# A change to a kernel

A Trainium2 kernel in raw Bass. Each change is traced through the code before it is run; then its result is given, and at the end why.

## The inputs

From the reference program:

~~~python
D_MODEL = 1024
BATCH = 1
SEQ = 4096
DEPTH = 1
CHUNK = 64
GLA_WIDTH = D_MODEL // 2
GLA_HEADS = 4
GLA_DV = GLA_WIDTH // GLA_HEADS
GLA_DK = GLA_DV // 2
GLA_KW = GLA_HEADS * GLA_DK
GLA_LOWRANK = 16
GLA_GATE_NORM = 16.0
HG_WIDTH = D_MODEL // 2
HG_EXPAND = 128
HG_HEADS = HG_WIDTH // HG_EXPAND
HG_DK = HG_EXPAND
HG_DV = HG_WIDTH // HG_HEADS
IN_WIDTHS = [GLA_KW, GLA_KW, GLA_WIDTH, GLA_WIDTH, GLA_LOWRANK,
             HG_WIDTH, HG_WIDTH, HG_WIDTH, HG_WIDTH, 2 * D_MODEL]
IN_TOTAL = int(sum(IN_WIDTHS))
IN_SPLITS = [int(s) for s in np.cumsum(IN_WIDTHS)[:-1]]
EPS = 1e-6
LB_FLOOR = 1e-30
kernel_name = "hybrid_gla_hgrn2_chunk_causal_adaln"
_drawn_inputs = setup_inputs
def setup_inputs(seed: int = 0) -> dict:
    key = jax.random.key(seed)
    ks = jax.random.split(key, 16)
    D = D_MODEL
    nrm = jax.random.normal
    f32 = jnp.float32
    return {
        "x": nrm(ks[0], (BATCH, SEQ, D), f32),
        "c": nrm(ks[1], (BATCH, D), f32),
        "norm_w": 1.0 + 0.02 * nrm(ks[2], (DEPTH, D), f32),
        "ada_w": nrm(ks[3], (DEPTH, D, 3 * D), f32) * D ** -0.5,
        "ada_b": 0.02 * nrm(ks[4], (DEPTH, 3 * D), f32),
        "w_in": nrm(ks[5], (DEPTH, D, IN_TOTAL), f32) * D ** -0.5,
        "gla_wa2": nrm(ks[6], (DEPTH, GLA_LOWRANK, GLA_KW), f32) * GLA_LOWRANK ** -0.5,
        "gla_ba": 0.1 * nrm(ks[7], (DEPTH, GLA_KW), f32),
        "gla_norm_w": 1.0 + 0.02 * nrm(ks[8], (DEPTH, GLA_DV), f32),
        "hgrn_gamma": nrm(ks[9], (DEPTH, HG_WIDTH), f32),
        "hgrn_norm_w": 1.0 + 0.02 * nrm(ks[10], (DEPTH, HG_DV), f32),
        "merge_b": 0.02 * nrm(ks[11], (DEPTH, 2 * D), f32),
        "w_up_gla": nrm(ks[12], (DEPTH, GLA_WIDTH, D), f32) * GLA_WIDTH ** -0.5,
        "w_up_hgrn": nrm(ks[13], (DEPTH, HG_WIDTH, D), f32) * HG_WIDTH ** -0.5,
        "w_out": nrm(ks[14], (DEPTH, D, D), f32) * D ** -0.5,
        "final_norm_w": 1.0 + 0.02 * nrm(ks[15], (D,), f32),
    }
def setup_inputs(seed=0):
    import zlib
    import numpy as np
    out = dict(_drawn_inputs(seed))
    spreads = {}
    factors = {'norm_w': 4.44,
     'gla_ba': 2.875,
     'gla_norm_w': 8.0,
     'hgrn_norm_w': 8.0,
     'merge_b': 8.0,
     'final_norm_w': 2.846}
    for name, (base, spread) in spreads.items():
        noise = np.random.default_rng([zlib.crc32(name.encode()), seed]).standard_normal(out[name].shape)
        drawn = base * np.exp(spread * noise) if base else spread * noise
        out[name] = __import__('jax').numpy.asarray(drawn.astype(out[name].dtype))
    for name, factor in factors.items():
        out[name] = (out[name] * factor).astype(out[name].dtype)
    return out
~~~

## The kernel

This version passes the check below. Parts that the changes do not touch are left out, as marked.

~~~python
import concourse.bass as bass
from concourse import mybir
from contextlib import ExitStack
P = 128
D = 1024
KT = D // P
T = 512
NT = T // P
CHUNK = 64
NC_BLK = T // CHUNK
LR = 16
GKW = 256
GW = GKW + LR
HEADS = 4
EPS = 1e-6
RAW, RING = 4, 3
SLOT_W = 4 * GW
F0, GK0, I0, GV0, GQ0, HQ0, GZ0, HZ0, MG0 = 0, 4, 6, 10, 14, 16, 20, 24, 28
MG_SLOT, UP_SLOT, _s = {}, {}, MG0
for _j in range(KT):
    for _g in range(2):
        MG_SLOT[_s] = (_j, _g)
# ... lines 23 to 29 left out
SLOTS = OUT0 + 8
UP_AT = {j: s for s, j in UP_SLOT.items()}
MG_AT = {v: s for s, v in MG_SLOT.items()}
STEP_AT = [GZ0 + i for i in range(8)]
OG_AT = [24, 24, 25, 26, 28, 28, 29, 29]
OT_AT = [28, 28, 28, 28, 29, 29, 30, 30]
XSQ_AT = [42, 42, 45, 46]
XR_AT = 48
XN_AT = [49, 51, 53, 56]
assert SLOTS == 60 and SLOTS % RAW == 0 and SLOTS % RING == 0
ADA_DVE = [5, 5, 6, 6, 3, 6]
ACT_LINKS, DVE_LINKS = 14, 23
def slot_width(s):
    return SLOT_W if GK0 <= s < I0 else 1024
class Signal:
    def __init__(self, sem, per, head=0):
        self.sem, self.per, self.head = sem, per, head
    def at(self, b, n):
        return b * self.per + (self.head + n)
def build(nc, x, xt, mod_in, cols, rows, w_stream, ada, out):
    fp32, f32r = mybir.dt.float32, mybir.dt.float32r
    ALU, ACT, AX = mybir.AluOpType, mybir.ActivationFunctionType, mybir.AxisListType
    NB = x.shape[0] // T
    ctx = ExitStack()
    with ctx:
        base = nc.sbuf_base
        top = [(base + 31) // 32 * 32]
        def sb(name, shape, dt, at=None):
            size = 4
            for n in shape[1:]:
                size *= n
            if at is None:
                at = top[0]
                top[0] = (at + size + 31) // 32 * 32
            return nc.alloc_sbuf_tensor_at(name, shape, dt, offset=at)
        def here():
            return top[0]
        def sem(name):
            return ctx.enter_context(nc.semaphore(name))
        def signal(name, per, head=0):
            return Signal(sem(name), per, head)
        h_at = here()
# ... lines 72 to 76 left out
        o_at = here()
# ... lines 78 to 81 left out
        pk = sb("pk", [P, NT, 512], fp32, at=o_at + 16384)
        y_g = sb("y_g", [P, NT, GKW], fp32, at=o_at + 24576)
        t3 = sb("t3", [P, NT, GKW], fp32, at=o_at + 28672)
        lf_lo = sb("lf_lo", [P, NT, 512], f32r, at=o_at)
        lf_hi = sb("lf_hi", [P, NT, 512], f32r, at=o_at + 8192)
        la_lo = sb("la_lo", [P, NT, GKW], f32r, at=o_at + 24576)
        la_hi = sb("la_hi", [P, NT, GKW], f32r, at=o_at + 28672)
        m_at = here()
        m_hi = sb("m_hi", [P, KT, T], f32r)
        m_lo = sb("m_lo", [P, KT, T], f32r)
        kdec_h = sb("kdec_h", [P, NT, 512], fp32, at=m_at)
        v_h = sb("v_h", [P, NT, 512], fp32, at=m_at + 8192)
        v_g = sb("v_g", [P, NT, 512], fp32, at=m_at + 16384)
        gk = sb("gk", [P, NT, GKW], fp32, at=m_at + 24576)
        ada_w = [sb(f"ada_w{n}", [P, KT, 512], fp32, at=at)
                 for n, at in enumerate((o_at, o_at + 16384, h_at + 16384, m_at + 16384))]
        mod_row = sb("mod_row", [P, 2 * D], fp32, at=m_at)
        gate_b = sb("gate_b", [P, D], fp32, at=m_at + 8192)
        q_at = here()
        q_h = sb("q_h", [P, HEADS, T], fp32)
        xn = sb("xn", [P, 2, D], fp32, at=q_at)
        xf = sb("xf", [P, 2, 2, T], fp32, at=q_at)
        q_g = sb("q_g", [P, 2, T], fp32)
        oraw_at = here()
# ... lines 106 to 113 left out
        kexp = sb("kexp", [P, NT, GKW], fp32, at=gates_at + 4096)
        h_tmp_at = here()
        h_tmp = sb("h_tmp", [P, KT, P], fp32)
        a_rows = sb("a_rows", [NC_BLK, 768], fp32, at=h_tmp_at)
        row_bc = sb("row_bc", [P, 4, 512], fp32)
        c1, c2, c3 = row_bc[:, 0, :], row_bc[:, 1, :], row_bc[:, 2, :]
        ba_bc = row_bc[:, 3, 0:GKW]
        gate_bc = sb("gate_bc", [P, D], fp32)
        fnw_bc = sb("fnw_bc", [P, D], fp32)
        ident = sb("ident", [P, P], fp32)
        tri = sb("tri", [P, 2, P], f32r)
        ind = sb("ind", [P, 2, NT, NC_BLK], f32r)
        masks = sb("masks", [P, 2, P + NT * NC_BLK], fp32, at=h_at)
        wa2 = sb("wa2", [P, GKW], fp32)
        lr = sb("lr", [P, NT, 32], fp32)
        n_cols = cols.shape[1]
        col = sb("col", [P, n_cols], fp32)
        cT, norm_w, merge_b, nw = col[:, 0:8], col[:, 8:16], col[:, 16:32], col[:, 32:34]
        ada_b = col[:, 34:50]
        a_col = sb("a_col", [P, KT], fp32)
        s_col = sb("s_col", [P, 2 * KT], fp32)
        small = sb("small", [P, 8], fp32)
# ... lines 136 to 146 left out
        def bank(name):
            return ctx.enter_context(nc.psum_tensor(name, [P, 512], fp32))
        A = [bank(f"A{i}") for i in range(4)]
        F = [bank(f"F{i}") for i in range(2)]
        R = [bank(f"R{i}") for i in range(2)]
        O_BANK = {4: F[0], 5: F[1], 6: F[1], 7: R[0]}
        Y_BANK = [F[0], F[1], R[0], R[1]]
        OT_BANK = A + R + A[0:2]
# ... lines 155 to 178 left out
        f_act = signal("f_act", 2)
        f_dve = signal("f_dve", 1)
        log_f_ready, lf_hi_done, lf_split = (signal("log_f_ready", 1), signal("lf_hi_done", 1),
                                             signal("lf_split", 1))
        grev_h_done, grev_h_used = signal("grev_h_done", 4), signal("grev_h_used", 4)
        kexp_h = signal("kexp_h", 1)
        kdec_h_ready = signal("kdec_h_ready", 1)
        grev_g_done, kexp_g = signal("grev_g_done", 1), signal("kexp_g", 2)
        kdec_g_ready = signal("kdec_g_ready", 1)
        gend_done, a_rows_ready = signal("gend_done", 1), signal("a_rows_ready", 2)
        aT_done, a_ready = signal("aT_done", 1), signal("a_ready", 1)
        dS_done, S_ready = signal("dS_done", 8), signal("S_ready", 8)
        o_done, o_copied = signal("o_done", 8), signal("o_copied", 8)
        o_sq, ssq_done = signal("o_sq", 8), signal("ssq_done", 8)
        rstd_ready = signal("rstd_ready", 8)
        o_scaled, og_ready = signal("o_scaled", 8), signal("og_ready", 8)
        oT_done = signal("oT_done", 8)
        o_hi_done, o_split = signal("o_hi_done", 8), signal("o_split", 8)
        xn_in = [signal(f"xn_in{r}", 32, -32) for r in range(2)]
# ... lines 198 to 218 left out
        def wait_tile(eng, b, group, t, s):
            if t < 3:
                eng.wait_ge(a_done.sem, a_done.at(b, 3 * group + t + 1))
            else:
                eng.wait_ge(slot_done.sem, slot_done.at(b, s + 1))
        def pair(j, first):
            return gates[:, j - 2, :, :] if first and j >= 2 else xf[:, j % 2, :, :]
        block = ctx.enter_context(nc.Block())
        @block.sync
        def _(sp):
            def load_w(s):
                r = s % RAW
                sp.dma_start(w_raw[:, r, 0:slot_width(s)],
                             w_stream[s, :, 0:slot_width(s)]).then_inc(raw_in[r].sem, 16)
            def load_x(nb, t):
                sp.dma_start(xn[:, t % 2, :],
                             x[bass.ds(nb * T + t * P, P), :]).then_inc(xn_in[t % 2].sem, 16)
            def load_first_x(t):
                sp.dma_start(xy[:, t, :], x[t * P:(t + 1) * P, :]).then_inc(first_x_in[t], 16)
            def load_pair(nb, j, first=False):
                sp.dma_start(pair(j, first), xt[bass.ds(nb * P, P), j * 2 * T:(j + 1) * 2 * T]
                             .rearrange("p (k n) -> p k n", k=2)).then_inc(
                                 first_xf_in[j] if first else xf_in[j % 2].sem, 16)
            def load_ada(n):
                for half in range(2):
                    ks = slice(4 * half, 4 * half + 4)
                    sp.dma_start(ada_w[n % 4][:, ks, :], ada[n, :, half * 2048:(half + 1) * 2048]
                                 .rearrange("p (k n) -> p k n", k=4)).then_inc(ada_in[n % 4][half], 16)
            def load_row(dst, at, signals=const_in):
                sp.dma_start(dst, rows[0:1, at:at + dst.shape[1]].partition_broadcast(P)
                             .rearrange("p a n -> p (a n)")).then_inc(signals, 16)
# ... lines 250 to 302 left out
        def _(pool):
            links = [0]
            def link(ins):
                links[0] += 1
                ins.then_inc(pool_link, 1)
                pool.wait_ge(pool_link, links[0])
            link(nc.gpsimd.memset(ident[:, :], 0.0))
            link(nc.gpsimd.affine_select(out=ident[:, :], in_=ident[:, :], compare_op=ALU.not_equal, fill=1.0,
                                         base=0, pattern=[[-1, P]], channel_multiplier=1))
            for v, val in ((0, 1.0), (1, 1.0 / 16.0)):
                link(nc.gpsimd.memset(masks[:, v, 0:P], val))
                link(nc.gpsimd.affine_select(out=masks[:, v, 0:P], in_=masks[:, v, 0:P], compare_op=ALU.is_gt,
                                             fill=0.0, base=0, pattern=[[-1, P]], channel_multiplier=1))
                link(nc.gpsimd.memset(masks[CHUNK:P, v, 0:CHUNK], 0.0))
                link(nc.gpsimd.memset(masks[:, v, P:P + NT * NC_BLK], 0.0))
                for t in range(NT):
                    for c in range(2):
                        at = P + t * NC_BLK + 2 * t + c
                        link(nc.gpsimd.memset(masks[c * CHUNK:(c + 1) * CHUNK, v, at:at + 1], val))
                link(nc.gpsimd.tensor_copy(tri[:, v, :], masks[:, v, 0:P]))
                link(nc.gpsimd.tensor_copy(ind[:, v, :, :].rearrange("p t c -> p (t c)"),
                                           masks[:, v, P:P + NT * NC_BLK]))
            link(nc.gpsimd.memset(mhalf[:, :], -0.5))
            link(nc.gpsimd.memset(eps_t[:, :], EPS))
            link(nc.gpsimd.memset(S_h[:, :, :, :], 0.0))
            link(nc.gpsimd.memset(lr[:, :, :], 0.0))
            nc.gpsimd.memset(S_g[:, :, :, :], 0.0).then_inc(consts, 1)
            pw = [0]
            def inverse_root(dst, src, ready):
                k = dst.shape[1]
                nc.gpsimd.tensor_tensor(dst, src, eps_t[:, 0:k], ALU.add).then_inc(pool_pow, 1)
                pw[0] += 1
                pool.wait_ge(pool_pow, pow_base(pw[0]))
                nc.gpsimd.tensor_tensor(dst, dst, mhalf[:, 0:k], ALU.pow).then_inc(ready.sem, 1)
            pow_base = lambda n: n
            def x_tile(nb, t):
                pool.wait_ge(x_sq.sem, x_sq.at(nb, t + 1))
                inverse_root(x_rs[:, t:t + 1], x_ss[:, t:t + 1], x_rstd)
# ... lines 341 to 343 left out
            PER = 8 + 2 * NT
# ... lines 345 to 362 left out
        def _(act):
            AF = nc.scalar.activation
            link_at = [None, 0, 0]
            def link(ins):
                link_at[1] += 1
                ins.then_inc(act_link, 1)
                act.wait_ge(act_link, link_at[0] * ACT_LINKS + (link_at[2] + link_at[1])
                            if link_at[0] is not None else link_at[1])
            def split_hi(b, s):
                act.wait_ge(raw_in[s % RAW].sem, raw_in[s % RAW].at(b, (s // RAW + 1) * 16))
                n = slot_width(s)
                AF(w_hi[:, s % RING, 0:n], w_raw[:, s % RAW, 0:n], ACT.Copy).then_inc(w_hi_done.sem, 1)
            def x_square(nb, t, first=False):
                if first:
                    act.wait_ge(first_x_in[t], 16)
                else:
                    act.wait_ge(xn_in[t % 2].sem, xn_in[t % 2].at(nb, (t // 2 + 1) * 16))
                if t:
                    act.wait_ge(x_sq.sem, x_sq.at(nb, t))
                link(AF(h_tmp[:, :, :].rearrange("p a n -> p (a n)"), xy[:, t, :] if first else xn[:, t % 2, :],
                        ACT.Square, scale=D ** -0.5, accum_out=x_ss[:, t:t + 1]))
                nc.scalar.activation(small[:, 0:1], x_ss[:, t:t + 1], ACT.Copy).then_inc(x_sq.sem, 1)
            def h_high(nb, j, first=False):
                act.wait_ge(x_scaled.sem, x_scaled.at(nb, j + 1))
                for kk in range(2):
                    k = 2 * j + kk
                    last = AF(h_hi[:, k, :], pair(j, first)[:, kk, :], ACT.Identity, bias=s_col[:, k:k + 1])
                last.then_inc(h_hi_done.sem, 1)
            act.wait_ge(col_in, 16)
            AF(c_act[:, :], cT, ACT.Sigmoid).then_inc(act_pre, 1)
            act.wait_ge(dve_pre, 1)
            AF(c2, c2, ACT.Exp).then_inc(act_pre, 1)
            for n in range(4):
                if n == 2:
# ... lines 397 to 412 left out
            def softplus_abs(buf, signals):
                link(AF(buf, buf, ACT.Abs))
                link(AF(buf, buf, ACT.Exp, scale=-1.0))
                AF(buf, buf, ACT.Ln, bias=1.0).then_inc(signals.sem, 1)
            flat = lambda t: t[:, :, :].rearrange("p t n -> p (t n)")
            def body(b, last):
                link_at[0], link_at[1] = b, 0
                for s in range(SLOTS):
# ... lines 421 to 424 left out
                    if s == GK0 + 1:
                        for t in range(NT):
                            wait_tile(act, b, 1, t, s)
                            AF(lr[:, t, 0:LR], A[t][:, GKW:GW], ACT.Copy)
                            AF(gk[:, t, :], A[t][:, 0:GKW], ACT.Copy).then_inc(gk_copied.sem, 1)
                    if s == I0 + 3:
                        for t in range(NT):
# ... lines 432 to 453 left out
                    if GQ0 <= s < HQ0:
                        n = s - GQ0
                        AF(q_g[:, n, :], F[n % 2][:, :], ACT.Copy, scale=0.125).then_inc(gq_used.sem, 1)
                    if HQ0 <= s < GZ0:
                        n = s - HQ0
# ... lines 459 to 488 left out
                    if s == 12:
                        act.wait_ge(log_f_ready.sem, log_f_ready.at(b, 1))
                        AF(flat(lf_hi), flat(z_f), ACT.Copy).then_inc(lf_hi_done.sem, 1)
                    if s == 13:
                        act.wait_ge(log_a_ready.sem, log_a_ready.at(b, 1))
                        AF(flat(la_hi), flat(y_g), ACT.Copy).then_inc(la_hi_done.sem, 1)
                    if s == 11:
                        act.wait_ge(y_added.sem, y_added.at(b, 1))
                        link(AF(flat(t3), flat(y_g), ACT.Abs))
                        link(AF(flat(t3), flat(t3), ACT.Exp, scale=-1.0))
                        AF(flat(t3), flat(t3), ACT.Ln, bias=1.0).then_inc(g_act.sem, 1)
                    if s == 16:
                        act.wait_ge(grev_h_used.sem, grev_h_used.at(b, 4))
                        AF(flat(pk), flat(pk), ACT.Exp).then_inc(kexp_h.sem, 1)
                        act.wait_ge(grev_g_done.sem, grev_g_done.at(b, 1))
                        for n in range(2):
                            AF(kexp[:, 2 * n:2 * n + 2, :].rearrange("p t n -> p (t n)"), R[n][:, :],
                               ACT.Exp).then_inc(kexp_g.sem, 1)
                    if s == 17:
                        act.wait_ge(gend_done.sem, gend_done.at(b, 1))
                        AF(a_rows[:, 0:512], R[0][0:NC_BLK, :], ACT.Exp).then_inc(a_rows_ready.sem, 1)
                        AF(a_rows[:, 512:768], R[1][0:NC_BLK, 0:GKW], ACT.Exp).then_inc(a_rows_ready.sem, 1)
                    for i in range(8):
                        if s == STEP_AT[i] + 1:
                            fam, t = divmod(i, 4)
                            if i == 0:
                                act.wait_ge(out_stored.sem, out_stored.at(b, 0))
                            act.wait_ge(o_done.sem, o_done.at(b, i + 1))
                            if fam == 0:
                                heads = o_tm[:, t, 0:512].rearrange("p (q r n) -> p q r n", q=2, r=2)
                                for r in range(2):
# ... lines 520 to 527 left out
                            AF(h_tmp[:, 0:4, :].rearrange("p a n -> p (a n)"),
                               o_tm[:, t, fam * 512:(fam + 1) * 512], ACT.Square,
                               scale=P ** -0.5).then_inc(o_sq.sem, 1)
                    for i in range(8):
                        if s == OT_AT[i]:
# ... lines 533 to 535 left out
                            AF(o_hi[:, 4 * fam:4 * fam + 4, t * P:(t + 1) * P],
                               src[:, :].rearrange("p (a n) -> p a n", a=4), ACT.Copy,
                               scale=nw[:, fam:fam + 1]).then_inc(o_hi_done.sem, 1)
                    if not last:
                        for t in range(NT):
# ... lines 541 to 551 left out
        def _(dve):
            V = nc.vector
            link_at = [None, 0, 0]
            def link(ins):
                link_at[1] += 1
                ins.then_inc(dve_link, 1)
                dve.wait_ge(dve_link, link_at[0] * DVE_LINKS + (link_at[2] + link_at[1])
                            if link_at[0] is not None else link_at[1])
            def split_lo(b, s):
                dve.wait_ge(w_hi_done.sem, w_hi_done.at(b, s + 1))
                n = slot_width(s)
                V.tensor_tensor(w_lo[:, s % RING, 0:n], w_raw[:, s % RAW, 0:n],
                                w_hi[:, s % RING, 0:n].bitcast(fp32), ALU.subtract).then_inc(w_split.sem, 1)
            def root_diagonals(nb):
                dve.wait_ge(x_rstd.sem, x_rstd.at(nb, NT))
                for t in range(NT):
                    last = V.tensor_scalar(h_tmp[:, t, :], ident[:, :], x_rs[:, t:t + 1], None, ALU.mult)
                last.then_inc(x_diag.sem, 1)
            def x_scale(nb, j, first=False):
                tiles = pair(j, first)
                dve.wait_ge(first_xf_in[j] if first else xf_in[j % 2].sem,
                            16 if first else xf_in[j % 2].at(nb, (j // 2 + 1) * 16))
                if j == 0:
                    dve.wait_ge(xr_done.sem, xr_done.at(nb, 1))
                for kk in range(2):
                    k = 2 * j + kk
                    last = V.scalar_tensor_tensor(out=tiles[:, kk, :], in0=tiles[:, kk, :],
                                                  scalar=a_col[:, k:k + 1], in1=R[0][:, :],
                                                  op0=ALU.mult, op1=ALU.mult)
                last.then_inc(x_scaled.sem, 1)
            def h_low(nb, j, first=False):
                dve.wait_ge(h_hi_done.sem, h_hi_done.at(nb, j + 1))
                dve.wait_ge(x_scaled.sem, x_scaled.at(nb, j + 1))
                for kk in range(2):
                    k = 2 * j + kk
                    last = V.scalar_tensor_tensor(out=h_lo[:, k, :], in0=pair(j, first)[:, kk, :],
                                                  scalar=s_col[:, k:k + 1], in1=h_hi[:, k, :].bitcast(fp32),
                                                  op0=ALU.add, op1=ALU.subtract)
                last.then_inc(h_split.sem, 1)
# ... lines 591 to 604 left out
            def mod_column(n):
                dve.wait_ge(modT, n + 1)
                V.tensor_tensor(s_col[:, 4 * n:4 * n + 4], F[n % 2][:, 0:512:P], ada_b[:, 4 * n:4 * n + 4],
                                ALU.add).then_inc(mod_col, 1)
# ... lines 609 to 659 left out
            def over_tiles(row, n):
                return row.unsqueeze(1).broadcast_to([P, NT, n])
            def body(b, last):
                link_at[0], link_at[1] = b, 0
                for s in range(SLOTS):
                    if s in (GZ0 + 3, HZ0 + 3):
                        fam = (s - GZ0) // 4
                        for t in range(NT):
                            dve.wait_ge(z_sig.sem, z_sig.at(b, 4 * fam + t + 1))
                            V.tensor_tensor(v_g[:, t, :], A[t][:, :], v_g[:, t, :],
                                            ALU.mult).then_inc(z_used.sem, 1)
                    if s in (OUT0 + 3, OUT0 + 7):
                        n = (s - OUT0) // 4
                        if n == 0:
                            dve.wait_ge(xy_in.sem, xy_in.at(b, 16))
                        for t in range(NT):
                            wait_tile(dve, b, 6 + n, t, s)
                            cols_ = slice(n * 512, (n + 1) * 512)
                            y_tmp = q_g[:, t % 2, :]
                            V.tensor_tensor(y_tmp, A[t][:, :], gate_bc[:, cols_], ALU.mult).then_inc(out_used.sem, 1)
                            dve.wait_ge(out_used.sem, out_used.at(b, 4 * n + t + 1))
                            ins = V.tensor_tensor(xy[:, t, cols_], xy[:, t, cols_], y_tmp, ALU.add)
# ... lines 682 to 686 left out
                    if HQ0 <= s < GZ0:
                        n = s - HQ0
                        dve.wait_ge(hq_sig.sem, hq_sig.at(b, n + 1))
                        V.scalar_tensor_tensor(out=q_h[:, n, :], in0=F[n % 2][:, :], scalar=float(P) ** -0.5,
                                               in1=gates[:, 0, n % 2, :], op0=ALU.mult,
                                               op1=ALU.mult).then_inc(hq_used.sem, 1)
                    if s in UP_SLOT:
                        j = UP_SLOT[s]
# ... lines 695 to 700 left out
                        V.tensor_tensor(gates[:, j % 2, 0, :], gates[:, j % 2, 0, :], gates[:, j % 2, 1, :],
                                        ALU.add).then_inc(up_used.sem, 1)
                    if not (last and s + RING >= SLOTS):
                        split_lo(b if s + RING < SLOTS else b + 1, (s + RING) % SLOTS)
                    if s in UP_SLOT:
                        dve.wait_ge(m_hi_done.sem, m_hi_done.at(b, j + 1))
                        V.tensor_tensor(m_lo[:, j, :], gates[:, j % 2, 0, :], m_hi[:, j, :].bitcast(fp32),
                                        ALU.subtract).then_inc(m_split.sem, 1)
                    if s == 6:
                        dve.wait_ge(f_act.sem, f_act.at(b, 1))
# ... lines 711 to 716 left out
                    if s == 8:
                        V.tensor_tensor(t1[:, :, :], z_f[:, :, :], over_tiles(c1, 512),
                                        ALU.subtract).then_inc(f_dve.sem, 1)
                        link(V.tensor_tensor(z_f[:, :, :], z_f[:, :, :], over_tiles(c1, 512), ALU.max))
                    if s == 11:
                        dve.wait_ge(f_act.sem, f_act.at(b, 2))
                        V.tensor_tensor(z_f[:, :, :], z_f[:, :, :], t1[:, :, :],
                                        ALU.add).then_inc(log_f_ready.sem, 1)
                    if s == 12:
                        dve.wait_ge(lf_hi_done.sem, lf_hi_done.at(b, 1))
                        V.tensor_tensor(lf_lo[:, :, :], z_f[:, :, :], lf_hi[:, :, :].bitcast(fp32),
                                        ALU.subtract).then_inc(lf_split.sem, 1)
                    if s == 13:
                        dve.wait_ge(la_hi_done.sem, la_hi_done.at(b, 1))
                        V.tensor_tensor(la_lo[:, :, :], y_g[:, :, :], la_hi[:, :, :].bitcast(fp32),
                                        ALU.subtract).then_inc(la_split.sem, 1)
                    if s == 9:
                        dve.wait_ge(y_done.sem, y_done.at(b, 1))
                        for t in range(NT):
                            ins = V.tensor_tensor(y_g[:, t, :], Y_BANK[t][:, 0:GKW], ba_bc, ALU.add)
                        ins.then_inc(y_added.sem, 1)
                    if s == 12:
                        dve.wait_ge(g_act.sem, g_act.at(b, 1))
                        V.scalar_tensor_tensor(out=y_g[:, :, :], in0=y_g[:, :, :], scalar=0.0, in1=t3[:, :, :],
                                               op0=ALU.min, op1=ALU.subtract).then_inc(log_a_ready.sem, 1)
                    if s in (14, 15):
                        for t in (0, 1) if s == 14 else (2, 3):
                            dve.wait_ge(grev_h_done.sem, grev_h_done.at(b, t + 1))
                            V.tensor_tensor(pk[:, t, :], R[t % 2][:, :], pk[:, t, :],
                                            ALU.subtract).then_inc(grev_h_used.sem, 1)
                    if s == 17:
                        dve.wait_ge(kexp_g.sem, kexp_g.at(b, 2))
                        V.tensor_tensor(gk[:, :, :], gk[:, :, :], kexp[:, :, :],
                                        ALU.mult).then_inc(kdec_g_ready.sem, 1)
                    if s == 18:
                        dve.wait_ge(kexp_h.sem, kexp_h.at(b, 1))
                        V.tensor_tensor(kdec_h[:, :, :], pk[:, :, :], over_tiles(c3, 512),
                                        ALU.mult).then_inc(kdec_h_ready.sem, 1)
                    if s == 19:
                        dve.wait_ge(aT_done.sem, aT_done.at(b, 1))
                        V.tensor_copy(a_cols[:, :, :], R[0][:, 0:6 * NC_BLK]
                                      .rearrange("p (i c) -> p i c", i=6)).then_inc(a_ready.sem, 1)
                        dve.wait_ge(a_ready.sem, a_ready.at(b, 1))
                    for i in range(8):
                        if s == STEP_AT[i]:
                            fam, t = divmod(i, 4)
# ... lines 763 to 781 left out
                    for i in range(8):
                        if s == STEP_AT[i] + 1:
                            fam, t = divmod(i, 4)
                            dve.wait_ge(o_sq.sem, o_sq.at(b, i + 1))
                            V.tensor_reduce(out=ssq[:, fam, 4 * t:4 * t + 4], in_=h_tmp[:, 0:4, :],
                                            axis=AX.X, op=ALU.add).then_inc(ssq_done.sem, 1)
                    for i in range(8):
                        fam, t = divmod(i, 4)
                        o_tile = o_tm[:, t, fam * 512:(fam + 1) * 512]
                        if s == STEP_AT[i] + 2:
                            dve.wait_ge(rstd_ready.sem, rstd_ready.at(b, i + 1))
                            heads = o_tile.rearrange("p (h n) -> p h n", h=HEADS)
                            V.tensor_tensor(heads, heads, rstd[:, fam, 4 * t:4 * t + 4].unsqueeze(2)
                                            .broadcast_to([P, HEADS, P]), ALU.mult).then_inc(o_scaled.sem, 1)
                        if s == OG_AT[i]:
                            dve.wait_ge(o_scaled.sem, o_scaled.at(b, i + 1))
                            dve.wait_ge(z_used.sem, z_used.at(b, i + 1))
                            V.tensor_tensor(o_tile, o_tile, v_g[:, t, :], ALU.mult).then_inc(og_ready.sem, 1)
                    for i in range(8):
                        if s == OT_AT[i]:
# ... lines 802 to 804 left out
                            V.scalar_tensor_tensor(
# ... lines 806 to 808 left out
                                in1=o_hi[:, 4 * fam:4 * fam + 4, frames].bitcast(fp32),
                                op0=ALU.mult, op1=ALU.subtract).then_inc(o_split.sem, 1)
                    if not last:
                        if s == XR_AT - 1:
# ... lines 813 to 818 left out
                    if s == 59:
                        for t in range(NT):
                            dve.wait_ge(y_rstd.sem, y_rstd.at(b, t + 1))
                            V.scalar_tensor_tensor(out=xy[:, t, :], in0=xy[:, t, :], scalar=y_rs[:, t:t + 1],
                                                   in1=fnw_bc[:, :], op0=ALU.mult,
                                                   op1=ALU.mult).then_inc(y_ready.sem, 1)
                assert last or link_at[1] == DVE_LINKS, f"DVE_LINKS {link_at[1]}"
            with dve.Fori(0, NB - 1) as b:
# ... lines 827 to 829 left out
        def _(pe):
            mm, tr = nc.tensor.matmul, nc.tensor.transpose
            ADA_BANK = A + A[2:4]
            def root_rows(nb):
                pe.wait_ge(x_diag.sem, x_diag.at(nb, 1))
                mm(R[0][:, :], one[:, :].broadcast_to([P, P]), h_tmp[:, 0:NT, :].rearrange("p t n -> p (t n)"),
                   start=True, stop=True).then_inc(xr_done.sem, 1)
            def modulation(n):
                pe.wait_ge(ada_in[n % 4][1], 16 * (n // 4 + 1))
                if n >= 4:
                    pe.wait_ge(mod_copied, n - 1)
                if ADA_DVE[n] < 4:
                    pe.wait_ge(ada_in[n % 4][0], 16 * (n // 4 + 1))
                for k in range(ADA_DVE[n], KT):
                    mm(ADA_BANK[n][:, :], c_act[:, k:k + 1].broadcast_to([P, P]), ada_w[n % 4][:, k, :],
                       start=(k == ADA_DVE[n]), stop=False)
                pe.wait_ge(ada_sum, n + 1)
                mm(ADA_BANK[n][:, :], one[:, :].broadcast_to([P, P]), ada_w[n % 4][:, 0, :],
                   start=False, stop=True).then_inc(ada_pe, 1)
            def mod_transpose(n):
                pe.wait_ge(mod_copied, n + 1)
                if n >= 2:
                    pe.wait_ge(mod_col, n - 1)
                for k in range(4):
                    last = tr(F[n % 2][:, k * P:(k + 1) * P], mod_row[:, (4 * n + k) * P:(4 * n + k + 1) * P],
                              ident[:, :])
                last.then_inc(modT, 1)
# ... lines 857 to 869 left out
            PASSES = ((0, 0), (0, 1), (1, 0))
            h_, w_, o_, m_ = (h_hi, h_lo), (w_hi, w_lo), (o_hi, o_lo), (m_hi, m_lo)
            def token_major(b, s, part, parts, k_per, width, src, free, free_n=(1, 2, 3, 4)):
                if s < GK0:
                    pe.wait_ge(h_split.sem, h_split.at(b, s + 1))
                for t in range(NT):
                    if part == 0:
                        pe.wait_ge(free.sem, free.at(b, free_n[t]))
                    for kk in range(k_per):
                        k = part * k_per + kk
                        for n, (ia, iw) in enumerate(PASSES):
                            last = mm(A[t][:, 0:width], src[ia][:, k, t * P:(t + 1) * P],
                                      w_[iw][:, s % RING, kk * width:(kk + 1) * width],
                                      start=(k == 0 and n == 0), stop=(k == KT - 1 and n == 2))
                    if t == NT - 1:
                        last.then_inc(slot_done.sem, 1)
                    elif part == parts - 1:
                        last.then_inc(a_done.sem, 1)
            def feature_major(b, s, dst):
                for k in range(KT):
                    for n, (iw, ia) in enumerate(PASSES):
                        last = mm(dst[:, :], w_[iw][:, s % RING, k * P:(k + 1) * P], h_[ia][:, k, :],
                                  start=(k == 0 and n == 0), stop=(k == KT - 1 and n == 2))
                last.then_inc(slot_done.sem, 1)
            def slot(b, s):
                if s == 19:
                    pe.wait_ge(a_rows_ready.sem, a_rows_ready.at(b, 2))
                pe.wait_ge(w_split.sem, w_split.at(b, s + 1))
                if s < GK0:
                    token_major(b, s, s - F0, 4, 2, 512, h_, out_used, (-3, -2, -1, 0))
                elif s < I0:
                    token_major(b, s, s - GK0, 2, 4, GW, h_, f_copied)
                elif s < GV0:
                    token_major(b, s, s - I0, 4, 2, 512, h_, gk_copied)
                elif s < GQ0:
                    token_major(b, s, s - GV0, 4, 2, 512, h_, i_copied)
                elif s < HQ0:
                    n = s - GQ0
                    if n == 0:
                        pe.wait_ge(y_added.sem, y_added.at(b, 1))
                    feature_major(b, s, F[n])
                elif s < GZ0:
                    n = s - HQ0
                    if n < 2:
                        pe.wait_ge(gq_used.sem, gq_used.at(b, n + 1))
                    else:
                        pe.wait_ge(hq_used.sem, hq_used.at(b, n - 1))
                    feature_major(b, s, F[n % 2])
                elif s < HZ0:
                    token_major(b, s, s - GZ0, 4, 2, 512, h_, gv_copied)
                elif s < MG0:
                    token_major(b, s, s - HZ0, 4, 2, 512, h_, z_used)
                elif s in MG_SLOT:
                    j, g = MG_SLOT[s]
                    if j == 0:
                        pe.wait_ge(o_copied.sem, o_copied.at(b, (5, 7)[g]))
                    else:
                        pe.wait_ge(mg_used.sem, mg_used.at(b, 2 * j + g - 1))
                    feature_major(b, s, F[g])
                elif s in UP_SLOT:
                    j = UP_SLOT[s]
                    if j == 0:
                        pe.wait_ge(o_split.sem, o_split.at(b, 8))
                    elif j >= 2:
                        pe.wait_ge(up_used.sem, up_used.at(b, j - 1))
                    for g in range(2):
                        for k in range(HEADS):
                            for n, (iw, ia) in enumerate(PASSES):
                                kk = 4 * g + k
                                last = mm(A[2 * (j % 2) + g][:, :], w_[iw][:, s % RING, kk * P:(kk + 1) * P],
                                          o_[ia][:, kk, :], start=(k == 0 and n == 0),
                                          stop=(k == HEADS - 1 and n == 2))
                    last.then_inc(slot_done.sem, 1)
                else:
                    n, part = divmod(s - OUT0, 4)
                    if n == 0:
                        pe.wait_ge(m_split.sem, m_split.at(b, 2 * part + 2))
                        token_major(b, s, part, 4, 2, 512, m_, up_used, (7, 7, 8, 8))
                    else:
                        token_major(b, s, part, 4, 2, 512, m_, out_used)
# ... lines 950 to 1010 left out
            def hosted(b, s, last_block):
                if s == 6:
                    pe.wait_ge(gk_copied.sem, gk_copied.at(b, 4))
                    tr(R[0][:, 0:P], lr[:, :, :].rearrange("p t n -> p (t n)"), ident[:, :]).then_inc(lrT_done.sem, 1)
                if s == 8:
                    pe.wait_ge(lrT_copied.sem, lrT_copied.at(b, 1))
# ... lines 1017 to 1019 left out
                        last = mm(Y_BANK[t][:, 0:GKW], lrT[rows_, :], wa2[rows_, :], start=True, stop=True)
                    last.then_inc(y_done.sem, 1)
                if s in (14, 15):
                    if s == 14:
                        pe.wait_ge(lf_split.sem, lf_split.at(b, 1))
                        pe.wait_ge(y_added.sem, y_added.at(b, 1))
                    for t in (0, 1) if s == 14 else (2, 3):
                        if t >= 2:
                            pe.wait_ge(grev_h_used.sem, grev_h_used.at(b, t - 1))
                        mm(R[t % 2][:, :], tri[:, 0, :], lf_hi[:, t, :], start=True, stop=False)
                        mm(R[t % 2][:, :], tri[:, 0, :], lf_lo[:, t, :], start=False,
                           stop=True).then_inc(grev_h_done.sem, 1)
                if s == 16:
                    pe.wait_ge(grev_h_used.sem, grev_h_used.at(b, 4))
                    pe.wait_ge(la_split.sem, la_split.at(b, 1))
                    for t in range(NT):
                        dst = R[t // 2][:, (t % 2) * GKW:(t % 2 + 1) * GKW]
                        mm(dst, tri[:, 1, :], la_hi[:, t, :], start=True, stop=False)
                        last = mm(dst, tri[:, 1, :], la_lo[:, t, :], start=False, stop=True)
                    last.then_inc(grev_g_done.sem, 1)
                if s == 17:
                    pe.wait_ge(kexp_g.sem, kexp_g.at(b, 2))
                    for bank_, v, n, halves in ((R[0], 0, 512, (lf_hi, lf_lo)), (R[1], 1, GKW, (la_hi, la_lo))):
                        for t in range(NT):
                            for q, half in enumerate(halves):
                                last = mm(bank_[0:NC_BLK, 0:n], ind[:, v, t, :], half[:, t, :],
                                          start=(t == 0 and q == 0), stop=(t == NT - 1 and q == 1))
                    last.then_inc(gend_done.sem, 1)
                if s == 19:
                    for i in range(6):
                        last = tr(R[0][:, i * NC_BLK:(i + 1) * NC_BLK], a_rows[:, i * P:(i + 1) * P],
                                  ident[0:NC_BLK, 0:NC_BLK])
                    last.then_inc(aT_done.sem, 1)
                for i in range(8):
                    if s == STEP_AT[i] + 1:
                        outputs(b, i)
                for i in range(8):
# ... lines 1057 to 1063 left out
            def body(b, last):
                for s in range(SLOTS):
                    slot(b, s)
                    hosted(b, s, last)
# ... lines 1068 to 1074 left out
    at, part = 0, {}
# ... lines 1076 to 1080 left out
    def put(s, m):
        k = m.shape[0] // P
        stream[s, :, 0:k * m.shape[1]] = m.reshape(k, P, -1).transpose(1, 0, 2).reshape(P, -1)
# ... lines 1084 to 1098 left out
    def as_cols(v):
        return v.reshape(-1, P).T
# ... lines 1101 to 1108 left out
def kernel(**inputs):
# ... lines 1110 to 1115 left out
    for name, a in layout(np, inp).items():
        a = np.ascontiguousarray(a)
        arrays[f"in_{name}"] = a
        aps[name] = nc.dram_tensor(f"in_{name}", a.shape, mybir.dt.from_np(a.dtype), kind="ExternalInput").ap()
    out = nc.dram_tensor("result", list(aps["x"].shape), mybir.dt.float32, kind="ExternalOutput").ap()
# ... lines 1121 to 1124 left out
~~~

## The check

Each version is built for the chip and then run in the instruction-level simulator with its race detector on. The run must end, and the outputs must be finite and agree with the reference within bounds. A version can fail by a data race, a semaphore race, a deadlock, NaN or inf, wrong values, a read of memory that it has not written, or a refusal by the build. The simulator fills memory that was never written with NaN and refuses most reads of bytes that still belong to an earlier tile.

## Change 1, to the kernel above

~~~diff
--- before.py
+++ after.py
@@ -93,6 +93,8 @@
         v_h = sb("v_h", [P, NT, 512], fp32, at=m_at + 8192)
         v_g = sb("v_g", [P, NT, 512], fp32, at=m_at + 16384)
         gk = sb("gk", [P, NT, GKW], fp32, at=m_at + 24576)
+        a_h = sb("a_h", [P, NT, 512], fp32, at=m_at)
+        a_g = sb("a_g", [P, NT, GKW], fp32, at=o_at + 24576)
         ada_w = [sb(f"ada_w{n}", [P, KT, 512], fp32, at=at)
                  for n, at in enumerate((o_at, o_at + 16384, h_at + 16384, m_at + 16384))]
         mod_row = sb("mod_row", [P, 2 * D], fp32, at=m_at)
@@ -122,8 +124,8 @@
         fnw_bc = sb("fnw_bc", [P, D], fp32)
         ident = sb("ident", [P, P], fp32)
         tri = sb("tri", [P, 2, P], f32r)
-        ind = sb("ind", [P, 2, NT, NC_BLK], f32r)
-        masks = sb("masks", [P, 2, P + NT * NC_BLK], fp32, at=h_at)
+        masks = sb("masks", [P, 2, P], fp32, at=h_at)
+        keep = sb("keep", [P, 1], fp32)
         wa2 = sb("wa2", [P, GKW], fp32)
         lr = sb("lr", [P, NT, 32], fp32)
         n_cols = cols.shape[1]
@@ -185,7 +187,8 @@
         kdec_h_ready = signal("kdec_h_ready", 1)
         grev_g_done, kexp_g = signal("grev_g_done", 1), signal("kexp_g", 2)
         kdec_g_ready = signal("kdec_g_ready", 1)
-        gend_done, a_rows_ready = signal("gend_done", 1), signal("a_rows_ready", 2)
+        a_h_exp, a_g_exp = signal("a_h_exp", 4), signal("a_g_exp", 2)
+        a_h_in, a_g_in = signal("a_h_in", 64), signal("a_g_in", 64)
         aT_done, a_ready = signal("aT_done", 1), signal("a_ready", 1)
         dS_done, S_ready = signal("dS_done", 8), signal("S_ready", 8)
         o_done, o_copied = signal("o_done", 8), signal("o_copied", 8)
@@ -314,14 +317,12 @@
                 link(nc.gpsimd.affine_select(out=masks[:, v, 0:P], in_=masks[:, v, 0:P], compare_op=ALU.is_gt,
                                              fill=0.0, base=0, pattern=[[-1, P]], channel_multiplier=1))
                 link(nc.gpsimd.memset(masks[CHUNK:P, v, 0:CHUNK], 0.0))
-                link(nc.gpsimd.memset(masks[:, v, P:P + NT * NC_BLK], 0.0))
-                for t in range(NT):
-                    for c in range(2):
-                        at = P + t * NC_BLK + 2 * t + c
-                        link(nc.gpsimd.memset(masks[c * CHUNK:(c + 1) * CHUNK, v, at:at + 1], val))
+                for c in range(2):
+                    last = (c + 1) * CHUNK - 1
+                    link(nc.gpsimd.memset(masks[c * CHUNK:(c + 1) * CHUNK, v, last:last + 1], val))
                 link(nc.gpsimd.tensor_copy(tri[:, v, :], masks[:, v, 0:P]))
-                link(nc.gpsimd.tensor_copy(ind[:, v, :, :].rearrange("p t c -> p (t c)"),
-                                           masks[:, v, P:P + NT * NC_BLK]))
+            link(nc.gpsimd.tensor_tensor(keep[:, :], ident[:, CHUNK - 1:CHUNK], ident[:, P - 1:P], ALU.add))
+            link(nc.gpsimd.tensor_scalar(keep[:, :], keep[:, :], -1.0, 1.0, ALU.mult, ALU.add))
             link(nc.gpsimd.memset(mhalf[:, :], -0.5))
             link(nc.gpsimd.memset(eps_t[:, :], EPS))
             link(nc.gpsimd.memset(S_h[:, :, :, :], 0.0))
@@ -497,17 +498,28 @@
                         link(AF(flat(t3), flat(y_g), ACT.Abs))
                         link(AF(flat(t3), flat(t3), ACT.Exp, scale=-1.0))
                         AF(flat(t3), flat(t3), ACT.Ln, bias=1.0).then_inc(g_act.sem, 1)
+                    if s in (14, 15):
+                        for t in (0, 1) if s == 14 else (2, 3):
+                            act.wait_ge(grev_h_done.sem, grev_h_done.at(b, t + 1))
+                            AF(a_h[:, t, :], R[t % 2][:, :], ACT.Exp).then_inc(a_h_exp.sem, 1)
+                        for t in (0, 1) if s == 14 else (2, 3):
+                            act.wait_ge(a_h_exp.sem, a_h_exp.at(b, t + 1))
+                            act.dma_start(a_rows[2 * t:2 * t + 2, 0:512],
+                                          a_h[CHUNK - 1:P:CHUNK, t, :]).then_inc(a_h_in.sem, 16)
                     if s == 16:
+                        act.wait_ge(grev_g_done.sem, grev_g_done.at(b, 1))
+                        for n in range(2):
+                            AF(a_g[:, 2 * n:2 * n + 2, :].rearrange("p t n -> p (t n)"), R[n][:, :],
+                               ACT.Exp).then_inc(a_g_exp.sem, 1)
+                        for n in range(2):
+                            AF(kexp[:, 2 * n:2 * n + 2, :].rearrange("p t n -> p (t n)"), R[n][:, :],
+                               ACT.Exp, scale=keep[:, 0:1]).then_inc(kexp_g.sem, 1)
+                        act.wait_ge(a_g_exp.sem, a_g_exp.at(b, 2))
+                        for t in range(NT):
+                            act.dma_start(a_rows[2 * t:2 * t + 2, 512:768],
+                                          a_g[CHUNK - 1:P:CHUNK, t, :]).then_inc(a_g_in.sem, 16)
                         act.wait_ge(grev_h_used.sem, grev_h_used.at(b, 4))
                         AF(flat(pk), flat(pk), ACT.Exp).then_inc(kexp_h.sem, 1)
-                        act.wait_ge(grev_g_done.sem, grev_g_done.at(b, 1))
-                        for n in range(2):
-                            AF(kexp[:, 2 * n:2 * n + 2, :].rearrange("p t n -> p (t n)"), R[n][:, :],
-                               ACT.Exp).then_inc(kexp_g.sem, 1)
-                    if s == 17:
-                        act.wait_ge(gend_done.sem, gend_done.at(b, 1))
-                        AF(a_rows[:, 0:512], R[0][0:NC_BLK, :], ACT.Exp).then_inc(a_rows_ready.sem, 1)
-                        AF(a_rows[:, 512:768], R[1][0:NC_BLK, 0:GKW], ACT.Exp).then_inc(a_rows_ready.sem, 1)
                     for i in range(8):
                         if s == STEP_AT[i] + 1:
                             fam, t = divmod(i, 4)
@@ -742,14 +754,17 @@
                     if s in (14, 15):
                         for t in (0, 1) if s == 14 else (2, 3):
                             dve.wait_ge(grev_h_done.sem, grev_h_done.at(b, t + 1))
-                            V.tensor_tensor(pk[:, t, :], R[t % 2][:, :], pk[:, t, :],
-                                            ALU.subtract).then_inc(grev_h_used.sem, 1)
+                            dve.wait_ge(a_h_exp.sem, a_h_exp.at(b, t + 1))
+                            V.scalar_tensor_tensor(out=pk[:, t, :], in0=R[t % 2][:, :], scalar=keep[:, 0:1],
+                                                   in1=pk[:, t, :], op0=ALU.mult,
+                                                   op1=ALU.subtract).then_inc(grev_h_used.sem, 1)
                     if s == 17:
                         dve.wait_ge(kexp_g.sem, kexp_g.at(b, 2))
                         V.tensor_tensor(gk[:, :, :], gk[:, :, :], kexp[:, :, :],
                                         ALU.mult).then_inc(kdec_g_ready.sem, 1)
                     if s == 18:
                         dve.wait_ge(kexp_h.sem, kexp_h.at(b, 1))
+                        dve.wait_ge(a_h_in.sem, a_h_in.at(b, 64))
                         V.tensor_tensor(kdec_h[:, :, :], pk[:, :, :], over_tiles(c3, 512),
                                         ALU.mult).then_inc(kdec_h_ready.sem, 1)
                     if s == 19:
@@ -893,7 +908,9 @@
                 last.then_inc(slot_done.sem, 1)
             def slot(b, s):
                 if s == 19:
-                    pe.wait_ge(a_rows_ready.sem, a_rows_ready.at(b, 2))
+                    pe.wait_ge(a_h_in.sem, a_h_in.at(b, 64))
+                    pe.wait_ge(a_g_in.sem, a_g_in.at(b, 64))
+                    pe.wait_ge(kexp_g.sem, kexp_g.at(b, 2))
                 pe.wait_ge(w_split.sem, w_split.at(b, s + 1))
                 if s < GK0:
                     token_major(b, s, s - F0, 4, 2, 512, h_, out_used, (-3, -2, -1, 0))
@@ -1037,14 +1054,6 @@
                         mm(dst, tri[:, 1, :], la_hi[:, t, :], start=True, stop=False)
                         last = mm(dst, tri[:, 1, :], la_lo[:, t, :], start=False, stop=True)
                     last.then_inc(grev_g_done.sem, 1)
-                if s == 17:
-                    pe.wait_ge(kexp_g.sem, kexp_g.at(b, 2))
-                    for bank_, v, n, halves in ((R[0], 0, 512, (lf_hi, lf_lo)), (R[1], 1, GKW, (la_hi, la_lo))):
-                        for t in range(NT):
-                            for q, half in enumerate(halves):
-                                last = mm(bank_[0:NC_BLK, 0:n], ind[:, v, t, :], half[:, t, :],
-                                          start=(t == 0 and q == 0), stop=(t == NT - 1 and q == 1))
-                    last.then_inc(gend_done.sem, 1)
                 if s == 19:
                     for i in range(6):
                         last = tr(R[0][:, i * NC_BLK:(i + 1) * NC_BLK], a_rows[:, i * P:(i + 1) * P],
~~~

### Trace

1. Hunks in order.
 - Allocation: `a_h` (8192 B at `m_at`, on `kdec_h`/`m_hi`); `a_g` (4096 B at `o_at + 24576`, on `y_g`/`la_lo`); `ind` removed; `masks` cut to `[P, 2, P]`; `keep` `[P, 1]` added.
 - Signals: `gend_done` and `a_rows_ready` leave; `a_h_exp` (4), `a_g_exp` (2), `a_h_in` (64), `a_g_in` (64) arrive.
 - Pool: columns 63 and 127 of `tri` filled; `keep` built.
 - ACT: at slots 14, 15 and 16, Exp from R into `a_h`, `a_g`, `kexp`, plus DMAs into `a_rows`; slot 17 work removed.
 - DVE: the `pk` update masks by `keep` and waits on `a_h_exp`; slot 18 waits on `a_h_in`.
 - PE: slot 19 waits changed; the `ind` matmuls at slot 17 removed.

2. Masks. `affine_select` with `is_gt`, pattern -1 and channel multiplier 1 keeps row k, column m where k > m; `memset(masks[CHUNK:P, v, 0:CHUNK], 0.0)` cuts the cross-chunk corner. Column 63 then has only zeros, as does column 127. The new loop gives c=0: rows 0..63, last=63; c=1: rows 64..127, last=127. Since the matmul computes `lhsT.T @ rhs`, output row 63 becomes the whole sum of chunk 2t and row 127 that of chunk 2t+1, with 1 or 1/16 as before. All other rows are unchanged.

3. Do rows 63 and 127 spoil the key decay? `keep` is ident column 63 plus column 127, so 1 on partitions 63 and 127; times -1 plus 1 gives 0 there and 1 elsewhere. `pk` becomes keep*R - pk, which is -pk on those rows, what 0 - pk gave. `kexp` becomes exp(0) = 1 there, also the earlier value. The sums are finite logs (`z_f` is built with a max against `c1`), so 0 times them makes no NaN; a strongly negative sum only underflows in Exp. The values close.

4. Who writes `keep` before its readers? Both Pool operations sit inside `link`, each with a wait, after `ident` and before the `consts` increment. ACT and DVE read it only behind `grev_h_done` or `grev_g_done`, PE products that use `tri`, built in the same Pool chain before `keep`. PE's wait on `consts` is in left-out lines; that increment publishes `tri` and `ident`, and it follows `keep`. `tri` itself is passed to PE under it, so `keep` is covered by the same edge.

5. Operand legality. `scale=keep[:, 0:1]` is a `[P, 1]` fp32 scale of an ACTIVATE, which the ScalarE page of the Trainium skill allows. The `scalar_tensor_tensor` has one PSUM tensor, one SBUF tensor and an SBUF pointer scalar, all from partition 0. Pool touches SBUF only. The DMA source `a_h[CHUNK - 1:P:CHUNK, t, :]` selects partitions 63 and 127 through dim 0, with 512 contiguous elements behind; destination `a_rows[2 * t:2 * t + 2, 0:512]` also moves partitions through dim 0. Shapes are `[2, 512]` and `[2, 256]` on both sides, with no cast, so an ACT-issued DMA suits.

6. Row order. The old `ind` put chunk 2t+c into row 2t+c. The DMA puts partition 63 into row 2t and 127 into row 2t+1; t=0 fills rows 0 and 1, t=3 fills 6 and 7. All 8 rows and 768 columns are written before the slot 19 transposes.

7. R banks at slots 14 and 15. ACT and DVE both read R[t % 2]: do they collide? DVE waits `a_h_exp.at(b, t + 1)`, incremented by the ACT read of that very tile, so the reads follow each other. PE overwrites R[0] for t=2 after `grev_h_used.at(b, 1)`, R[1] for t=3 after value 2; each of those DVE reads follows the ACT read. At slot 16 PE waits `grev_h_used` 4, then both pairs of reads of R are on ACT alone. The next printed PE write to R is slot 19; the added `kexp_g.at(b, 2)` replaces the wait lost with slot 17. The slot work of 17 and 18 uses F[1] and F[0].

8. `a_h` on `m_hi`. Could PE still read the former block's `m_hi` in the OUT slots? ACT writes after `grev_h_done`, which PE raises after those matmuls, and MATMULs complete in program order. DVE's read of `m_hi` precedes `m_split` 8, which PE awaited at part 3. Block 0's `mod_row` was read by PE transposes earlier in PE order. The later writer, `kdec_h` at slot 18, waits `kexp_h`, behind the ACT writes, and `a_h_in.at(b, 64)`, behind all four DMA reads. The region is safe at both ends.

9. `a_g` on `la_lo`. With the slot 17 matmuls gone, the last reader of `la_lo` is the slot 16 group; ACT waits `grev_g_done` before writing. The first overwriter of that span is the `o_lo` stage, in slot 29. DVE has waited `aT_done`, whose transposes follow PE's wait on `a_g_in` 64. ACT's slot 28 writes come behind PE work after that as well, via `o_done`. The DMA reads are finished by then.

10. `a_rows` on `h_tmp`, now written from slot 14 by DMA instead of ACT at 17. Former users: `root_rows` on PE read it at slot 48 of the preceding block, earlier in PE order than `grev_h_done`; `root_diagonals` on DVE came before that through `x_diag`. ACT's own earlier writes to it sit ahead of the Exp whose `a_h_exp` is awaited, and the ACT queue is strict FIFO. The next writer is Square at slot 21, which waits `o_done`, after the PE transposes. Nothing printed writes `h_tmp` in slots 14 to 19.

11. DMA after compute. Issue order on ACT is not completion, and the code does not rely on it: `act.wait_ge(a_h_exp.sem, a_h_exp.at(b, t + 1))` precedes each `a_h` DMA, and `a_g_exp` 2 precedes the `a_g` group. The semaphores are shared by four DMAs, a danger the DMA page of the Trainium skill warns of for partial counts. Do any partial waits exist? All ask for 64, i.e. b*64 + 64: 64 in block 0, 128 in block 1, 512 in block 7 (NB = 8). A later block cannot fill the count early: its DMAs need that block's `grev_h_done`, which PE raises after its own full-count wait at slot 19. DVE's slot 18 wait also precedes the DVE work that later block needs.

12. Deadlock. ACT at 14 needs PE's hosted 14, resting on `lf_split` (DVE slot 12) and `w_split` 15 (DVE slot 11). DVE at 14 needs `a_h_exp` 1 and 2 from ACT slot 14. PE at 15 needs `grev_h_used` 1 and 2 from that DVE step; ACT at 15 needs PE at 15; DVE at 15 needs ACT at 15. PE at 16 needs `grev_h_used` 4 and `la_split` (DVE 13). ACT at 16 then needs `grev_g_done`, and its `grev_h_used` wait is already met. DVE 17 and 18 and PE 19 look only at ACT 16. The `split_hi` call inside ACT's body is left out, but neither placement around the new block closes a cycle: ACT at 14 waits on PE work whose weights were split by DVE slot 11.

13. Bookkeeping. The new ACT and DVE instructions do not use `link`, so `ACT_LINKS` and `DVE_LINKS` hold. SBUF shrinks: 256 B of `ind` against one padded 32 B `keep`. Printed users of `gend_done`, `a_rows_ready` and `ind` are all removed; left-out lines are not judged.

14. Weighing. No fault was found in arithmetic, order or legality. The riskiest new access is the DMA read of `a_h` under `kdec_h`'s bytes; `dve.wait_ge(a_h_in.sem, a_h_in.at(b, 64))` closes it. What remains open is in left-out lines and the partition-strided DMA source. The forecast is a pass.

Verdict before the run: it passes the check (chance of passing: 83 in 100).

### Result

The version passed the check. It also gave the right result on a Trainium2 chip.

## Why change 1 passed

A near version failed with a data race:

~~~text
PsumBankConflict: PSUM bank conflict (core 0): DVE READ(R0) and the earlier Activation READ(R0) both use PSUM bank 6, partitions 0-31, and nothing orders them: the earlier instruction is Activation instruction #76 and engine DVE is only synchronized with Activation instructions through #75.
Prior Instruction I-1153 : ACT Activation wait:S[grev_h_done]>=R[Activation_tmp_1150] out=[dt.float32@a_h_71_set:[[2048, 128], [1, 512]]] in=[dt.float32@R0_set:[[512, 128], [1, 512]], 0, 1, 0] func=ActivationFunctionType.Exp  update:S[a_h_exp]++1
[cut]
~~~

From that version to this one:

~~~diff
--- before.py
+++ after.py
@@ -755,4 +755,5 @@
                         for t in (0, 1) if s == 14 else (2, 3):
                             dve.wait_ge(grev_h_done.sem, grev_h_done.at(b, t + 1))
+                            dve.wait_ge(a_h_exp.sem, a_h_exp.at(b, t + 1))
                             V.scalar_tensor_tensor(out=pk[:, t, :], in0=R[t % 2][:, :], scalar=keep[:, 0:1],
                                                    in1=pk[:, t, :], op0=ALU.mult,
@@ -1043,5 +1044,4 @@
                         if t >= 2:
                             pe.wait_ge(grev_h_used.sem, grev_h_used.at(b, t - 1))
-                            pe.wait_ge(a_h_exp.sem, a_h_exp.at(b, t - 1))
                         mm(R[t % 2][:, :], tri[:, 0, :], lf_hi[:, t, :], start=True, stop=False)
                         mm(R[t % 2][:, :], tri[:, 0, :], lf_lo[:, t, :], start=False,
@@ -1049,5 +1049,4 @@
                 if s == 16:
                     pe.wait_ge(grev_h_used.sem, grev_h_used.at(b, 4))
-                    pe.wait_ge(a_h_exp.sem, a_h_exp.at(b, 4))
                     pe.wait_ge(la_split.sem, la_split.at(b, 1))
                     for t in range(NT):
~~~

The easiest place to break was R at slots 14 and 15. The change gives each bank a second reader: ACT runs `AF(a_h[:, t, :], R[t % 2][:, :], ACT.Exp)` while DVE reads the same `R[t % 2]` to update `pk`, and both wait for the same `grev_h_done` value. The Trainium skill's PSUM page says two different engines on one bank and quadrant collide, reads against reads included.

In this version `dve.wait_ge(a_h_exp.sem, a_h_exp.at(b, t + 1))` makes DVE wait for the Exp of that very tile. The near version lacked that line, and its message reports `DVE READ(R0)` and the `Activation READ(R0)` on bank 6, partitions 0-31, unordered. The ACT side is I-1153, which writes `a_h` and increments `a_h_exp`; the DVE instruction is likely the masked `pk` update.

The near version made PE wait on `a_h_exp` instead, which protects R from the next write but does not separate the two readers. With DVE waiting, `grev_h_used` already implies the Exp is done, so PE's two `a_h_exp` waits could go. At slot 16 ACT alone reads R, and PE's slot 19 wait on `kexp_g` guards the next printed write. Before the change DVE was the only printed reader of R in slots 14 and 15.

The trace in hindsight. The forecast was right, and step 7 decided it: it asked whether ACT and DVE collide on R and closed on the `a_h_exp` wait.

Step 12 has a false claim: "DVE 17 and 18 and PE 19 look only at ACT 16". DVE at 18 and PE at 19 also wait for `a_h_in` 64, filled by the DMAs ACT issues at slots 14 and 15; those come earlier in ACT's order, so no cycle follows.

Step 9's first overwriter rests on left-out buffer declarations, and step 10's `root_rows` at slot 48 on left-out `hosted` lines. The result settles the partition-strided DMA source left open in step 14: it built, passed, and the chip's result was right.

To carry over. When a change adds a second engine's read of a PSUM bank, check that one reader waits for the other; a wait on the next writer does not separate two reads released by the same semaphore value.
